# A change to a kernel

A Trainium2 kernel in Tile. Each change is traced through the code before it is run; then its result is given, and at the end why.

## The reference

~~~python
import jax, jax.numpy as jnp
from jax import lax
import numpy as np
D_MODEL = 1024
BATCH = 1
SEQ = 1024
DEPTH = 2
N_MIXERS = 2
HEAD_DIM = 64
N_Q_HEADS = D_MODEL // HEAD_DIM
N_KV_HEADS = N_Q_HEADS // 4
GROUP = N_Q_HEADS // N_KV_HEADS
Q_DIM = N_Q_HEADS * HEAD_DIM
KV_DIM = N_KV_HEADS * HEAD_DIM
QKV_DIM = Q_DIM + 2 * KV_DIM
WINDOW = 128
BLOCK = 128
ROT_DIM = HEAD_DIM // 4
ROPE_THETA = 500000.0
NEG_INF = -1e30
HGRN_DK = 128
HGRN_HEADS = D_MODEL // HGRN_DK
HGRN_DV = D_MODEL // HGRN_HEADS
CHUNK = 64
D_FF = 4 * D_MODEL
NORM_EPS = 1e-5
N_ATTN_LAYERS = (DEPTH + N_MIXERS - 1) // N_MIXERS
N_HGRN_LAYERS = DEPTH // N_MIXERS
kernel_name = "hybrid_swa_sink_hgrn2_sqrelu"
def rmsnorm(x, gain):
    xf = x.astype(jnp.float32)
    y = xf * lax.rsqrt(jnp.mean(jnp.square(xf), axis=-1, keepdims=True) + NORM_EPS)
    return (y * gain.astype(jnp.float32)).astype(x.dtype)
def rotary_tables(positions):
    inv_freq = ROPE_THETA ** (-jnp.arange(0, ROT_DIM, 2, dtype=jnp.float32) / ROT_DIM)
    ang = positions.astype(jnp.float32)[..., None] * inv_freq
    return jnp.cos(ang), jnp.sin(ang)
def apply_partial_rotary(x, cos, sin):
    half = ROT_DIM // 2
    cos = cos.astype(x.dtype)
    sin = sin.astype(x.dtype)
    x1 = x[..., :half]
    x2 = x[..., half:ROT_DIM]
    return jnp.concatenate([x1 * cos - x2 * sin, x2 * cos + x1 * sin, x[..., ROT_DIM:]], axis=-1)
def sliding_window_attention(h, positions, w_qkv, b_qkv, sinks, w_o):
    bsz, seq, _ = h.shape
    nb = seq // BLOCK
    qkv = h @ w_qkv + b_qkv
    q = qkv[..., :Q_DIM].reshape(bsz, seq, N_KV_HEADS, GROUP, HEAD_DIM)
    k = qkv[..., Q_DIM:Q_DIM + KV_DIM].reshape(bsz, seq, N_KV_HEADS, HEAD_DIM)
    v = qkv[..., Q_DIM + KV_DIM:].reshape(bsz, seq, N_KV_HEADS, HEAD_DIM)
    cos, sin = rotary_tables(positions)
    q = apply_partial_rotary(q, cos[:, :, None, None, :], sin[:, :, None, None, :])
    k = apply_partial_rotary(k, cos[:, :, None, :], sin[:, :, None, :])
    qb = q.reshape(bsz, nb, BLOCK, N_KV_HEADS, GROUP, HEAD_DIM)
    def band(t):
        tp = jnp.pad(t, ((0, 0), (BLOCK, 0), (0, 0), (0, 0)))
        tp = tp.reshape(bsz, nb + 1, BLOCK, N_KV_HEADS, HEAD_DIM)
        return jnp.concatenate([tp[:, :-1], tp[:, 1:]], axis=2)
    kb = band(k)
    vb = band(v)
    scores = jnp.einsum('bnqkgd,bnskd->bnkgqs', qb, kb).astype(jnp.float32) * (HEAD_DIM ** -0.5)
    qi = jnp.arange(BLOCK)[:, None]
    kj = jnp.arange(2 * BLOCK)[None, :]
    delta = qi + BLOCK - kj
    key_pos = jnp.arange(nb)[:, None, None] * BLOCK + kj[None] - BLOCK
    mask = (delta >= 0) & (delta < WINDOW) & (key_pos >= 0)
    scores = jnp.where(mask[None, :, None, None], scores, NEG_INF)
    sink = sinks.astype(jnp.float32).reshape(1, 1, N_KV_HEADS, GROUP, 1, 1)
    m = jnp.maximum(jnp.max(scores, axis=-1, keepdims=True), sink)
    e = jnp.exp(scores - m)
    probs = e / (jnp.sum(e, axis=-1, keepdims=True) + jnp.exp(sink - m))
    out = jnp.einsum('bnkgqs,bnskd->bnqkgd', probs.astype(vb.dtype), vb)
    return out.reshape(bsz, seq, Q_DIM) @ w_o
def hgrn2_recurrence(h, lower_bound, w_in, g_norm, w_o):
    bsz, seq, _ = h.shape
    nc = seq // CHUNK
    q, f, i, g = jnp.split(h @ w_in, 4, axis=-1)
    q = jax.nn.silu(q.astype(jnp.float32))
    lb = lower_bound.astype(jnp.float32)
    forget = lb + (1.0 - lb) * jax.nn.sigmoid(f.astype(jnp.float32))
    k = 1.0 - forget
    log_f = jnp.log(forget)
    def to_chunks(t, d):
        return t.reshape(bsz, nc, CHUNK, HGRN_HEADS, d).transpose(1, 0, 3, 2, 4)
    xs = (to_chunks(q, HGRN_DK), to_chunks(k, HGRN_DK),
          to_chunks(i.astype(jnp.float32), HGRN_DV), to_chunks(log_f, HGRN_DK))
    causal = jnp.tril(jnp.ones((CHUNK, CHUNK), dtype=bool))
    def chunk_step(state, inp):
        qc, kc, vc, lc = inp
        b = jnp.cumsum(lc, axis=2)
        o_inter = jnp.einsum('bhtd,bhde->bhte', qc * jnp.exp(b), state)
        diff = b[:, :, :, None, :] - b[:, :, None, :, :]
        decay = jnp.exp(jnp.where(causal[None, None, :, :, None], diff, -jnp.inf))
        scores = jnp.einsum('bhtd,bhtsd,bhsd->bhts', qc, decay, kc)
        o_intra = jnp.einsum('bhts,bhse->bhte', scores, vc)
        b_last = b[:, :, -1]
        new_state = jnp.exp(b_last)[..., None] * state + jnp.einsum(
            'bhsd,bhse->bhde', kc * jnp.exp(b_last[:, :, None, :] - b), vc)
        return new_state, o_inter + o_intra
    state0 = jnp.zeros((bsz, HGRN_HEADS, HGRN_DK, HGRN_DV), jnp.float32)
    _, o = lax.scan(chunk_step, state0, xs)
    o = o.transpose(1, 0, 3, 2, 4).reshape(bsz, seq, HGRN_HEADS * HGRN_DV)
    o = rmsnorm(o, g_norm) * jax.nn.silu(g.astype(jnp.float32))
    return o.astype(h.dtype) @ w_o
def sqrelu_mlp(h, w_up, w_down):
    return jnp.square(jax.nn.relu(h @ w_up)) @ w_down
def setup_inputs(seed: int = 0) -> dict:
    key = jax.random.key(seed)
    ks = jax.random.split(key, 16)
    f32 = jnp.float32
    def nrm(k, shape, scale):
        return jax.random.normal(k, shape, f32) * scale
    x = jax.random.normal(ks[0], (BATCH, SEQ, D_MODEL), f32)
    positions = jnp.broadcast_to(jnp.arange(SEQ, dtype=jnp.int32)[None, :], (BATCH, SEQ))
    return {
        "x": x,
        "positions": positions,
        "mix_norm": 1.0 + nrm(ks[1], (DEPTH, D_MODEL), 0.02),
        "mlp_norm": 1.0 + nrm(ks[2], (DEPTH, D_MODEL), 0.02),
        "final_norm": 1.0 + nrm(ks[3], (D_MODEL,), 0.02),
        "attn_w_qkv": nrm(ks[4], (N_ATTN_LAYERS, D_MODEL, QKV_DIM), D_MODEL ** -0.5),
        "attn_b_qkv": nrm(ks[5], (N_ATTN_LAYERS, QKV_DIM), 0.02),
        "attn_sinks": nrm(ks[6], (N_ATTN_LAYERS, N_Q_HEADS), 0.5),
        "attn_w_o": nrm(ks[7], (N_ATTN_LAYERS, Q_DIM, D_MODEL), Q_DIM ** -0.5),
        "hgrn_w_in": nrm(ks[8], (N_HGRN_LAYERS, D_MODEL, 4 * D_MODEL), D_MODEL ** -0.5),
        "hgrn_g_norm": 1.0 + nrm(ks[9], (N_HGRN_LAYERS, HGRN_HEADS * HGRN_DV), 0.02),
        "hgrn_w_o": nrm(ks[10], (N_HGRN_LAYERS, HGRN_HEADS * HGRN_DV, D_MODEL), D_MODEL ** -0.5),
        "hgrn_lower_bounds": nrm(ks[11], (DEPTH, HGRN_HEADS * HGRN_DK), 0.1),
        "mlp_w_up": nrm(ks[12], (DEPTH, D_MODEL, D_FF), D_MODEL ** -0.5),
        "mlp_w_down": nrm(ks[13], (DEPTH, D_FF, D_MODEL), D_FF ** -0.5),
    }
def reference(x, positions, mix_norm, mlp_norm, final_norm, attn_w_qkv, attn_b_qkv, attn_sinks,
              attn_w_o, hgrn_w_in, hgrn_g_norm, hgrn_w_o, hgrn_lower_bounds, mlp_w_up, mlp_w_down):
    lbs = jnp.cumsum(jax.nn.softmax(hgrn_lower_bounds.astype(jnp.float32), axis=0), axis=0)
    lbs = lbs - lbs[0:1]
    for layer in range(DEPTH):
        j = layer // N_MIXERS
        h = rmsnorm(x, mix_norm[layer])
        if layer % N_MIXERS == 0:
            y = sliding_window_attention(h, positions, attn_w_qkv[j], attn_b_qkv[j],
                                         attn_sinks[j], attn_w_o[j])
        else:
            y = hgrn2_recurrence(h, lbs[layer], hgrn_w_in[j], hgrn_g_norm[j], hgrn_w_o[j])
        x = x + y.astype(x.dtype)
        h = rmsnorm(x, mlp_norm[layer])
        x = x + sqrelu_mlp(h, mlp_w_up[layer], mlp_w_down[layer]).astype(x.dtype)
    return rmsnorm(x, final_norm)
_drawn_inputs = setup_inputs
def setup_inputs(seed=0):
    import zlib
    import numpy as np
    out = dict(_drawn_inputs(seed))
    spreads = {}
    factors = {'mix_norm': 4.24,
     'final_norm': 8.943,
     'attn_sinks': 37.87,
     'hgrn_g_norm': 22.663,
     'hgrn_lower_bounds': 8.0,
     'mlp_norm': 5.717}
    for name, (base, spread) in spreads.items():
        noise = np.random.default_rng([zlib.crc32(name.encode()), seed]).standard_normal(out[name].shape)
        drawn = base * np.exp(spread * noise) if base else spread * noise
        out[name] = __import__('jax').numpy.asarray(drawn.astype(out[name].dtype))
    for name, factor in factors.items():
        out[name] = (out[name] * factor).astype(out[name].dtype)
    return out
~~~

## The kernel

This version passes the check below. Parts that the changes do not touch are left out, as marked.

~~~python
import heapq
from contextlib import ExitStack
import numpy as np
import concourse.bass as bass
import concourse.tile as tile
from concourse import mybir
from concourse.masks import make_identity
F32 = mybir.dt.float32
F32R = mybir.dt.float32r
I32 = mybir.dt.int32
AF = mybir.ActivationFunctionType
ALU = mybir.AluOpType
AX = mybir.AxisListType
P = 128
T = 1024
D = 1024
KT = D // P
NH = 2
TH = T // NH
FF = 4096
MT = FF // P
# ... lines 22 to 25 left out
HD = 64
ROT = 16
NBLK = T // P
BPH = NBLK // NH
# ... lines 30 to 35 left out
CH = 64
# ... lines 37 to 52 left out
    def to_broadcast(self, shape):
        return self._then("to_broadcast", (shape,), {})
# ... lines 55 to 67 left out
        self.freed, self.previous, self.read = 0.0, None, {}
# ... lines 69 to 92 left out
class Op:
    __slots__ = ("ways", "tail", "bufs", "first", "before", "after", "banks", "table", "rank", "form", "index",
                 "wait", "ready", "engine", "begin", "end", "late", "then")
# ... lines 96 to 107 left out
READERS = {"ACT": "DVE", "DVE": "ACT"}
TABLES = {AF.Sqrt: "sqrt", AF.Sin: "sin", AF.Exp: "exp", AF.Tanh: "exp"}
WAIT = 0.5
FIRST = {"SP": 700.0, "PE": 850.0, "ACT": 700.0, "DVE": 800.0, "Pool": 800.0}
# ... lines 112 to 121 stand in the diff
    def tile(self, pool, bufs, shape, dtype, tag, name):
        return View(Buf(pool, bufs, shape, dtype, tag, name))
    def add(self, ways, outs, ins, tail=0.0, form=None, table=None):
        op = Op()
        op.ways, op.tail, op.form, op.table, op.index = ways, tail, form, table, len(self.ops)
        lead = self.lead
        if any(isinstance(v, View) and v.buf.tag == "p" for v in ins):
            lead = max(lead, EVACUATE)
        op.late = None
        op.rank, op.after, op.first = (len(self.ops) - lead, len(self.ops)), [], []
        before, bufs = set(), {}
# ... lines 133 to 142 left out
        op.bufs, op.before = list(bufs), list(before)
# ... lines 144 to 153 left out
    def forward(self):
        free_at, pending, ready, done, form, table = dict(FIRST), {}, {}, [], None, None
        slots, queue = {}, {}
        for key, bufs in self.tags.items():
# ... lines 158 to 173 left out
        for op in self.ops:
            op.wait, op.ready, op.engine = len(op.before) + len(op.bufs), 0.0, None
# ... lines 176 to 179 left out
        for key in self.tags:
            give(key)
        def better_elsewhere(op, e, t):
            waiting = sum(o.ways[e][1] for _, o in ready[e] if not o.engine and len(o.ways) == 1)
            for other, (_, cost) in op.ways.items():
                if other != e:
                    ahead = sum(o.ways[other][1] for r, o in ready.get(other, ()) if r < op.rank and not o.engine)
                    if max(t, free_at.get(other, 0.0)) + ahead + cost < t + op.ways[e][1] + WEIGH * waiting:
# ... lines 188 to 264 left out
        last = None
# ... lines 266 to 321 left out
class Net:
    def __init__(self, ctx, tc, io):
        self.nc, self.io = tc.nc, io
# ... lines 325 to 328 left out
        self.pp = ctx.enter_context(tc.tile_pool(name="ps", bufs=1, space=bass.MemoryType.PSUM))
        self.dram = ctx.enter_context(tc.tile_pool(name="dr", bufs=1, space=bass.MemoryType.DRAM))
        nc = self.nc
        self.par = self.const((P, N_PAR))
# ... lines 333 to 341 left out
        self.ident = self.const((P, P))
# ... lines 343 to 346 left out
        ps = self.psum(tag)
        for _ in range(n):
# ... lines 349 to 354 left out
    def a(self, dt=F32, shape=(P, TH)):
        return self.tile("a", BUFS["a"], shape, dt)
    def t(self, dt=F32, shape=(P, TH), tag="t"):
        return self.tile(tag, BUFS[tag], shape, dt)
    def psum(self, tag="p"):
        return self.tile(tag, BUFS[tag], (P, TH), F32, self.pp)
    def op(self, engine, fn, outs, ins, cost, *args, tail=0.0, form=None, table=None, **kw):
        self.s.add({engine: self.call(fn, *args, **kw) + (cost,)}, outs, ins, tail, form, table)
# ... lines 363 to 366 left out
    def keep(self, v):
        d = self.tile(f"d{self.n}", 1, (P, TH), F32, self.dram)
        self.dma(d, v, 4 * P * TH)
        return d
    def dma(self, out, in_, nbytes):
        self.op("SP", self.nc.sync.dma_start, [out], [in_], max(450.0, nbytes / 320.0), out, in_, tail=LOAD if isinstance(out, View) and out.buf.tag[0] != "d" else STORE)
# ... lines 373 to 388 left out
    def copy(self, out, in_, n=TH, engines=("ACT",), psum=True, more=0.0):
        ways = {"ACT": self.call(self.nc.scalar.copy, out, in_) + ((52 if psum else 94) + n * 0.834 + more,)}
        ways["DVE"] = self.call(self.nc.vector.tensor_copy, out, in_) + (70 + n * (1.04 if psum else 0.52),)
        self.s.add({e: ways[e] for e in engines}, [out], [in_])
    def tt(self, e, out, x, y, alu, n=TH, more=0.0):
        cost = {"DVE": 70 + n * 1.04 + more, "Pool": 147 + n * 2.105}
        engines = ("DVE",) if e == "any" else (e,)
        ways = {e: self.call(self.engine(e).tensor_tensor, out, x, y, alu) + (cost[e],) for e in engines}
        self.s.add(ways, [out], [x, y])
    def stt(self, out, x, scalar, y, op0, op1, n=TH, more=0.0):
        self.op("DVE", self.nc.vector.scalar_tensor_tensor, [out], [x, scalar, y], 70 + n * 1.04 + more + 60 * isinstance(scalar, View),
                out, x, scalar, y, op0, op1)
# ... lines 401 to 405 left out
    def mm(self, out, lhsT, rhs, start, stop, n=TH, rate=1.0, form="whole", late=(), **kw):
        cost = FULL.get(n, n / 2.25 + 4) if rate == 1.0 else n * rate / 2.4 + 4
        self.op("PE", self.nc.tensor.matmul, [out], [lhsT, rhs, *late], cost, out, lhsT, rhs, start=start, stop=stop, form=form, **kw)
    def mm3(self, out, w, x, start, stop, n=TH, **kw):
        (wh, wl), (xh, xl) = w, x
        self.mm(out, wh, xh, start, False, n, **kw)
        self.mm(out, wh, xl, False, False, n, **kw)
        self.mm(out, wl, xh, False, stop, n, **kw)
    def transpose(self, out, in_):
        self.op("PE", self.nc.tensor.transpose, [out], [in_, self.ident], 109, out, in_, self.ident, form="whole")
    def gain(self, which, kt):
        return self.par[:, which * KT + kt : which * KT + kt + 1]
    def raw(self, src):
# ... lines 419 to 428 stand in the diff
        self.s.lead = LEAD
        w = [self.weight_split(self.raw(src[:, c : c + TH])) for c in (0, TH)]
        self.s.lead = 0
        return w
    def blocks(self, w):
        return [(hi[:, c : c + P], lo[:, c : c + P]) for hi, lo in w for c in range(0, TH, P)]
    def split(self, src, new=None):
        hi, lo = ((new or self.a)(F32R) for _ in range(2))
        self.copy(hi, src, TH, psum=False)
        self.tt("any", lo, src, hi.bitcast(F32), ALU.subtract)
        return hi, lo
    def load_x(self, halves=range(NH)):
        self.x = self.x or [[None] * NH for _ in range(KT)]
        for hf in halves:
# ... lines 443 to 445 left out
    def sum_squares(self, tiles, n=TH):
        acc = None
        for x in tiles:
            sq = self.t()[:, :n]
            self.act(sq, x, AF.Square, n)
            if acc is not None:
                self.tt("any", acc, acc, sq, ALU.add, n)
            acc = sq if acc is None else acc
        return acc
    def token_rstd(self, acc, inner=1.0, outer=1.0, n=TH, keep=False, more=(), busy=(0, 0)):
        ps = self.psum("q")
        nb = n // P
        parts = [acc, *more]
        for i, z in enumerate(parts):
            for j in range(nb):
                first, last = (j == 0, j == nb - 1) if more else (True, True)
                self.mm(ps[:, j : j + 1], z[:, j * P : j * P + P], self.mean, i == 0 and first, i == len(parts) - 1 and last, P, 2,
                        skip_group_check=bool(more))
            if busy[i > 0]:
                self.warm(self.ident, busy[i > 0], "q", 217.0)
        v, y, z = (self.t(F32, (P, BPH), "sm")[:, :nb] for _ in range(3))
        self.ts("DVE", v, ps[:, :nb], inner, EPS, ALU.mult, ALU.add, 4)
        self.act(y, v, AF.Sqrt, 4)
        self.op("DVE", self.nc.vector.reciprocal, [y], [y], 100, y, y)
        self.tt("DVE", z, y, y, ALU.mult, 4)
        self.stt(z, v, -0.5 * outer, z, ALU.mult, ALU.mult, 4)
        if keep:
            y, r = self.const((P, BPH)), y
        else:
            r = y
        self.stt(y, z, 1.5 * outer, r, ALU.add, ALU.mult, 4)
        return y
    def lay_out(self):
        for v in (self.par, self.ones, self.ident, self.prev_mask, self.mean, self.eps, self.neg, *self.square[:1]):
            v.buf.handle()
        for tag in ("a", "t", "wr", "wh", "wl"):
# ... lines 482 to 490 stand in the diff
    def scaled(self, which, hf):
        h = []
        for kt in range(KT):
            x, gain = self.x[kt][hf], self.gain(which, kt)
            hi, lo = self.a(F32R), self.a(F32R)
# ... lines 496 to 502 stand in the diff
            r = self.t()
            self.act(r, c, AF.Relu)
            self.stt(r, c, 0.0, r, ALU.max, ALU.mult)
        else:
            on_dve = self.call(self.nc.vector.scalar_tensor_tensor, c, c, 0.0, c, ALU.max, ALU.mult)[0]
            steps = [self.call(self.nc.scalar.activation, c, c, func)[0] for func in (AF.Relu, AF.Square)]
            def on_act():
                for step in steps:
                    step()
            self.s.add({"ACT": (on_act, 2 * (94 + TH * 0.834) + 150), "DVE": (on_dve, 70 + TH * 1.04)}, [c], [c])
        self.hid[m, hf] = self.keep(r)
# ... lines 514 to 517 left out
    def weigh(self, hf):
        y = self.token_rstd(self.sum_squares([self.x[kt][hf] for kt in range(KT)]))
        self.tt("DVE", self.square[hf], y, y, ALU.mult, 4)
        self.spill(hf)
    def begin(self, which):
        self.b, self.u = {k: [] for k in range(1, 8)}, []
        for kt in range(KT):
# ... lines 525 to 528 left out
    def finish(self, which, upper_first=False, keep=False):
# ... lines 530 to 556 left out
        for j in range(HK):
            z = stored(j + HK)
            self.tt("any", z, z, t[j], ALU.subtract)
            x[4].append(self.split(z))
            if keep:
                self.u4.append(self.keep(z))
        return x
# ... lines 564 to 574 stand in the diff
        for j in range(HK):
            c = slice(j * P, j * P + P)
            self.mm3(ps, (w[0][:, c], w[1][:, c]), x[j], start and j == 0, j == HK - 1, n, **more)
    def strassen_weights(self, first, second, done=(), inner=()):
        self.s.lead = LEAD
# ... lines 580 to 585 left out
        order = [(1, a[0, 0]), (5, s1), (2, a[0, 1]), (6, s2), (3, s4), (7, s3), (4, a[1, 1])]
        order = [(name, z) for name, z in order if name not in done]
        own = {2: a[0, 1], 3: s4}
        for leaf, rows, names, places in inner:
            if rows:
                up, low = (z if isinstance(z, View) else own[z] if isinstance(z, int) else self.raw(z) for z in rows)
                upper, lower = self.t(tag="m"), self.t(tag="m")
                L, R = slice(0, 2 * P), slice(2 * P, TH)
# ... lines 594 to 602 left out
        self.s.lead = 0
        return w
    def inner_operands(self, own, kept, homes):
# ... lines 606 to 610 left out
        L, R = slice(0, 2 * P), slice(2 * P, TH)
# ... lines 612 to 615 left out
        def split(name, z):
            y = self.split(z, new if homes else self.t)
            x[name] = [tuple(v[:, c] for v in y) for c in (L, R)] if homes else self.put_by(y)
# ... lines 619 to 643 left out
    def inner_products(self, leaf, w, x, sums, steps):
        main, side = (self.psum()[:, : 2 * P] for _ in range(2))
        L, R = slice(0, 2 * P), slice(2 * P, TH)
# ... lines 647 to 649 left out
        for step in steps:
            for name in step:
                ps, tile, first, start, (i, c) = of[name]
                y = x[name]
                if len(y) == 2 and isinstance(y[0], View):
                    got = [self.t(F32R) for _ in y]
# ... lines 656 to 658 left out
                more = {} if start else {"skip_group_check": True}
# ... lines 660 to 664 left out
            more = yield
            while more:
                w, more = more, (yield)
    def pair_first(self, m):
        self.s.lead = LEAD
        up = self.io["up"][self.layer, m]
        w = [self.weight_split(self.raw(up[:, c : c + TH])) for c in (0, TH)]
        self.s.lead = 0
        main, own, u1 = self.psum("q"), self.psum(), self.t()
        self.product(main, w[0], self.b[1], True)
        self.copy(u1, main)
        self.product(own, w[1], self.b[2], True)
        self.tt("DVE", u1, own, u1, ALU.add)
        self.square_relu(m, 0, u1, False)
        return main
    def pair(self, m, x, leaves):
# ... lines 681 to 695 stand in the diff
            return z
        def leaf(i, steps):
            return self.inner_products(i, w, self.quarters[i], [z for _, z in self.sums[i][-2:]], steps)
# ... lines 699 to 717 stand in the diff
        between(1)
        self.product(main, w[6], x[6], False)
        u2 = read(main)
        if leaves:
# ... lines 722 to 742 left out
        if leaves and odd:
            next(z3)
        self.tt("any", p5, p5, u3, ALU.add)
        self.square_relu(m + half, 1, p5, False)
        if not leaves:
# ... lines 748 to 757 stand in the diff
                self.square_relu(n, 0, u, False)
        self.sums[4].append((m + half, u3))
        if last:
            next(z4)
# ... lines 762 to 764 left out
            for n, u in self.sums[3][-2:]:
                self.square_relu(n, 1, u, False)
            for n, u in self.sums[4][-2:]:
                self.square_relu(n, 0, u, False)
# ... lines 769 to 781 stand in the diff
        self.dma(z, self.hid[p + i * MT // 2, hf], 4 * P * TH)
        return z
    def operands(self, name, p, T, S, held=False):
        a = lambda i, k: self.raw(self.io["down"][self.layer, k, p, :, i])
        h = lambda i, hf: self.hidden(i, hf, p)
        def sum_of(tile, x, y, alu=ALU.subtract):
            self.tt("any", tile, x, y, alu)
# ... lines 789 to 792 left out
        elif name == 5:
            first, q00 = self.corner
# ... lines 795 to 810 left out
        got = self.split(w) if held else self.weight_split(w), self.split(x)
# ... lines 812 to 814 left out
    def down(self, cut):
        n, ahead = MT // 2, 2
        T, S, y = {}, {}, {}
        main = [self.psum("q") for _ in range(HK)]
        side = [self.psum() for m in range(HK)]
        def products(names, ps, ws, start, stop, tokens=slice(0, TH), ms=range(HK)):
            for p in ps:
                for name in names:
                    (wh, wl), (xh, xl) = ws[name, p]
# ... lines 824 to 830 stand in the diff
        def run_pass(names, held=0, kept=()):
            ws, todo = {}, list(range(n))
            for p in range(n):
                while todo and todo[0] <= p + ahead or (todo and todo[0] >= n - held and p >= n - held - 1):
# ... lines 835 to 840 left out
        def scaled_sum(hf, out, z, tokens=slice(0, TH)):
            k = tokens.stop - tokens.start
            u = self.t(tag="m")[:, :k]
            self.tt("DVE", u, z, self.r[hf][:, tokens], ALU.mult, k)
            part = out[:, tokens].only(tokens.start)
            self.tt("any", part, u, part, ALU.add, k)
        def residual(m, hf):
            z = self.a()
            self.dma(z, self.x[m][hf], 4 * P * TH)
            return z
# ... lines 851 to 863 left out
        for hf in range(NH):
            self.copy(self.r[hf], self.spread(self.square[hf], r=side[hf]))
        for m in range(HK):
            self.tt("DVE", y[0, 1, m], y[0, 1, m], y[1, 1, m], ALU.add)
        run_pass((7,))
        parts = [self.t() for _ in range(HK)]
        for m in range(HK):
# ... lines 871 to 890 stand in the diff
            scaled_sum(0, z, main[m])
            self.x[m + HK][0] = z
        if not cut:
            held = 4
# ... lines 895 to 915 left out
        self.op("DVE", self.nc.vector.tensor_copy, [posf], [pos], 100, posf, pos)
# ... lines 917 to 938 left out
        for cg in range(3):
# ... lines 940 to 951 left out
        half = ROT // 2
# ... lines 953 to 959 left out
        yc, ys = prod
# ... lines 961 to 974 left out
    def rows(self, g):
        lo, hi = slice(0, HD), slice(HD, P)
        return (hi, lo) if g % 2 else (lo, hi)
    def first_loads(self):
        ahead = []
# ... lines 980 to 986 stand in the diff
            self.op("PE", self.nc.tensor.transpose, [ps], [rows, self.ident], 109, ps[:, k * ROWS : k * ROWS + ROWS],
                    rows[:ROWS, k * P : k * P + P], self.ident[:ROWS, :ROWS], form="whole")
        self.copy(self.par, ps[:, :N_PAR], N_PAR)
        for kt in range(KT):
# ... lines 991 to 995 left out
        self.s.lead = 0
        return ahead
    def qkv(self, hf, h, r, ahead=()):
        blocks = range(hf * BPH, hf * BPH + BPH)
        for cg in range(3):
            ps = {n: self.psum() for n in blocks}
            for kt in range(KT):
# ... lines 1003 to 1009 stand in the diff
                    tok = slice((n % BPH) * P, (n % BPH) * P + P)
                    self.mm3(ps[n], (hh[:, tok], hl[:, tok]), w, kt == 0, kt == KT - 1)
                    if kt == KT - 1:
                        self.projected(cg, n, ps[n], r[:, n % BPH : n % BPH + 1])
# ... lines 1014 to 1039 left out
        for i, (first, end) in enumerate(K_SPANS):
# ... lines 1041 to 1051 left out
        blocks = range(hf * BPH, hf * BPH + BPH)
# ... lines 1053 to 1098 left out
        for jj, ps in enumerate(scores):
# ... lines 1100 to 1105 left out
        self.op("DVE", self.nc.vector.tensor_reduce, [mx], [m], 610, mx, m[:, :, : P + 1], AX.X, ALU.max, negate=True)
# ... lines 1107 to 1114 left out
        own, v = self.t(F32, (P, 4, P)), self.v[n // 2].only(n)[:, n % 2, g * HD : g * HD + HD]
# ... lines 1116 to 1142 left out
        ahead = self.first_loads()
# ... lines 1144 to 1184 left out
    def put_by(self, views):
        return [self.keep(v.bitcast(F32)) for v in views]
    def take_back(self, kept):
        views = [self.a(F32R) for _ in kept]
        for v, k in zip(views, kept):
            self.dma(v.bitcast(F32), k, 4 * P * TH)
        return views
    def two_first(self, which, e, x):
        self.s.lead = LEAD
        w = [self.weight_split(self.raw(self.io["win"][which[0], e][:, c : c + TH])) for c in (0, TH)]
        self.s.lead = 0
        main, own, y0 = self.psum(), self.psum(), self.t()
# ... lines 1197 to 1201 left out
    def two(self, which, e, x, out, begun=None):
        w = self.strassen_weights(*(self.io["win"][i, e] for i in which), (1, 2) if begun else ())
        main, y0 = begun or (self.psum(), self.t())
        side, own = self.psum(), begun or self.psum()
# ... lines 1206 to 1234 left out
        for hf in range(NH):
# ... lines 1236 to 1245 left out
        for hf in range(NH):
# ... lines 1247 to 1258 left out
    def recurrence(self, e, gates, totals, out):
        nc = self.nc
        NC = NH * BPH
# ... lines 1262 to 1265 left out
        later = lambda z, H: z.rearrange("p (n a h) -> p n a h", a=2, h=H)[:, :, 1]
        at = 0
        def level(lg, part, qs, ks, late):
            H = 1 << lg
# ... lines 1270 to 1274 left out
        def merge(lg, part):
            H = 1 << lg
# ... lines 1277 to 1283 left out
        own = self.psum("q").rearrange("p (c t) -> p c t", c=NC)
        part = part_of(self.psum("q"), 0)
        first = [self.t() for _ in range(NH)]
# ... lines 1287 to 1289 left out
        for hf, (q, k) in enumerate(zip(qs, ks)):
# ... lines 1291 to 1299 left out
        at, tot, qs, ks = self.double(1, qs, ks, tot, tots, at)
# ... lines 1301 to 1322 left out
        for hf in range(NH):
# ... lines 1324 to 1329 left out
        at, tot, qs, ks = self.double(CH, qs, ks, tot, tots, at)
        back = [self.back(gates[hf][i]) for hf in range(NH) for i in (4, 3)]
        yield
        state = None
        for hf, (q, k) in enumerate(zip(qs, ks)):
# ... lines 1335 to 1362 left out
            self.act(sq, o, AF.Square)
            if hf < len(totals):
                self.tt("any", totals[hf], totals[hf], sq, ALU.add)
            else:
# ... lines 1367 to 1375 stand in the diff
        self.dma(z, kept, 4 * P * TH)
        return z
    def double(self, H, qs, ks, tot, tots, at, apart=False):
        n, new, out = TH // (2 * H), [], ([], [])
        for hf in range(NH):
            tv = tot[hf].rearrange("p (n a) -> p n a", a=2)
            for i, z in enumerate((qs[hf], ks[hf])):
# ... lines 1383 to 1385 left out
                if apart:
                    self.copy(yv[:, :, i].only(i), zv[:, :, i], TH // 2, ("ACT",), False)
                    self.tt("any", yv[:, :, changed].only(changed), zv[:, :, changed], factor, ALU.mult, TH // 2)
                else:
                    self.tt("any", yv[:, :, changed], zv[:, :, changed], factor, ALU.mult, TH // 2)
                out[i].append(y)
# ... lines 1392 to 1411 stand in the diff
    def hgrn_first(self, layer):
        run(self.begin(layer))
        self.rs = [self.token_rstd(self.sum_squares([self.x[kt][0] for kt in range(KT)]), keep=True)]
        self.spill(0)
    def hgrn(self, layer):
        self.hgrn_constants()
        x, r = self.finish(layer, True), [self.a() for _ in range(NH)]
        begun = [self.two_first(which, 0, x) for which in ((0, 3), (1, 2))]
        self.rs.append(self.token_rstd(self.sum_squares([self.x[kt][1] for kt in range(KT)]), keep=True))
# ... lines 1421 to 1438 stand in the diff
        first, last = self.sum_squares(xs[HK:] + xs[: HK - 1], n), self.sum_squares(xs[HK - 1 : HK], n)
        ends = n < TH and tokens.stop == TH
        y = self.token_rstd(first, n=n, more=[last], busy=(3, 4) if ends else (0, 0))
        r, rs = self.spread(y, n), self.t()[:, :n]
        self.copy(rs, self.spread(y, n) if ends else r, n)
        self.s.lead = -200
        per = TH // n
        for k in range(0, KT, per):
            pair = self.a().rearrange("p (k t) -> p k t", k=per)
# ... lines 1448 to 1456 left out
        self.s.lead = 0
def run(pieces):
    for _ in pieces:
        pass
def interleave(main, other, n_main, n_other):
    done = 0
    for k, _ in enumerate(main):
# ... lines 1464 to 1467 left out
    before = iter(())
    for unit in units:
        for _ in range(n):
# ... lines 1471 to 1473 left out
        before = unit
    run(before)
def layout(i):
    f = np.ascontiguousarray
    col = lambda v: v.reshape(-1, P).T
    par = np.concatenate(
# ... lines 1480 to 1486 left out
    rows = [
# ... lines 1488 to 1490 left out
    return {
        "x": f(i["x"][0].reshape(NH, TH, KT, P).transpose(0, 2, 3, 1)),
        "par": f(np.concatenate([par, col(lb)], axis=1).reshape(P, -1, ROWS).transpose(2, 1, 0).reshape(ROWS, -1)),
        "pos": f(i["positions"][0].reshape(NBLK, P).T),
        "sinks": f(i["attn_sinks"][0]),
        "bqkv": f(bq[cols].reshape(3, TH)),
# ... lines 1497 to 1503 stand in the diff
def build(arrays, phases):
    import concourse.bacc as bacc
    nc = bacc.Bacc("TRN2", target_bir_lowering=False, num_devices=1)
    io = {
        k: nc.dram_tensor(f"in_{k}", a.shape, mybir.dt.from_np(a.dtype), kind="ExternalInput").ap()
        for k, a in arrays.items()
    }
    io["out"] = nc.dram_tensor("out", (NH, KT, P, TH), F32, kind="ExternalOutput").ap()
# ... lines 1512 to 1519 left out
    for hf, _ in net.mlp(False):
# ... lines 1521 to 1523 left out
    for hf, tokens in net.mlp(True):
# ... lines 1525 to 1532 left out
~~~

## The check

Each version is built for the chip and then run in the instruction-level simulator with its race detector on. The run must end, and the outputs must be finite and agree with the reference within bounds. A version can fail by a data race, a semaphore race, a deadlock, NaN or inf, wrong values, a read of memory that it has not written, or a refusal by the build. The simulator fills memory that was never written with NaN and refuses most reads of bytes that still belong to an earlier tile. Tile gives a tile its slot at its first write; tiles of one tag take their slots in the order in which the code first writes them, while other ready work may be reordered; a deadlock over slots is found when the kernel is built.

## Change 1, to the kernel above

~~~diff
--- before.py
+++ after.py
@@ -112,10 +112,14 @@
 TABLE, REUSE, PASSES = 1283.0, 200.0, 4
 FULL = {512: 227.3, 256: 119.8}
 LEAD = 100
-WARM = 10
+BEHIND = 120
+WARM = 11
 ROWS = 16
 EVACUATE = 100
 HK = KT // 2
+INNER = 2, 4
+FIRSTS = 2, 2
+ORDER, AHEAD, HELD = (1, 5, 2, 6, 3, 7, 4), 2, (3, 7, 4)
 class Schedule:
     def __init__(self):
         self.ops, self.tags, self.lead = [], {}, 0
@@ -419,10 +423,10 @@
         r = self.tile("wr", BUFS["wr"], (P, TH), F32)
         self.dma(r, src, 4 * P * TH)
         return r
-    def weight_split(self, z, first=0):
+    def weight_split(self, z, first=0, engines=("ACT",)):
         hi, lo = (self.tile(tag, BUFS[tag], (P, TH), F32R) for tag in ("wh", "wl"))
         c, n = slice(first, TH), TH - first
-        self.copy(hi[:, c], z[:, c], n, psum=False)
+        self.copy(hi[:, c], z[:, c], n, engines, False)
         self.tt("any", lo[:, c], z[:, c], hi[:, c].bitcast(F32), ALU.subtract, n)
         return hi, lo
     def weight(self, src):
@@ -482,9 +486,10 @@
             for k in range(BUFS[tag]):
                 self.pool.tile([P, TH], F32, tag=f"{tag}_{k}", name=f"{tag}_first{k}", bufs=1)
     def spread(self, y, n=TH, r=None):
-        r = (r or self.psum("q"))[:, :n]
+        own, r = r is None, (r or self.psum("q"))[:, :n]
+        more = {} if own else {"skip_group_check": True}
         for j in range(n // P):
-            self.mm(r[:, j * P : j * P + P], y[:, j : j + 1].to_broadcast([P, P]), self.ident, True, True, P, 4)
+            self.mm(r[:, j * P : j * P + P], y[:, j : j + 1].to_broadcast([P, P]), self.ident, own or j == 0, True, P, 4, **more)
         return r
     def rstd(self, acc, inner=1.0, outer=1.0, n=TH):
         return self.spread(self.token_rstd(acc, inner, outer, n), n)
@@ -496,7 +501,11 @@
             self.act(hi, x, AF.Copy, scale=gain)
             self.stt(lo, x, gain, hi.bitcast(F32), ALU.mult, ALU.subtract)
             h.append((hi, lo))
-        return h, self.token_rstd(self.sum_squares([self.x[kt][hf] for kt in range(KT)]))
+        total = self.sum_squares([self.x[kt][hf] for kt in range(KT)])
+        self.s.lead = 0 if hf else -BEHIND
+        r = self.token_rstd(total)
+        self.s.lead = 0
+        return h, r
     def square_relu(self, m, hf, c, psum):
         r = c
         if psum:
@@ -564,11 +573,13 @@
     def mlp_first(self, layer):
         self.layer, self.hid, self.y = layer, {}, {}
         yield from self.begin(2 + layer)
-        self.weigh(0)
+        if not layer:
+            self.weigh(0)
     def mlp_second(self):
-        self.first = [self.pair_first(m) for m in range(2)]
+        self.first = [self.pair_first(m) for m in range(FIRSTS[self.layer])]
         x = self.finish(2 + self.layer, keep=True)
-        self.weigh(1)
+        if not self.layer:
+            self.weigh(1)
         return x
     def product(self, ps, w, x, start, n=TH):
         more = {} if start else {"skip_group_check": True}
@@ -681,15 +692,16 @@
         up, half = self.io["up"][self.layer], MT // 2
         last, odd = m == half - 1, m % 2
         inner, four = [], ("12", "56", "73", "4")
+        if leaves and odd and m >= FIRSTS[self.layer]:
+            inner.append((2, (up[m - 1][:, TH:], 2), four, (1, 3, 5, 7)))
         if leaves and odd:
-            inner.append((2, (up[m - 1][:, TH:], 2), four, (1, 3, 5, 7)))
             inner.append((3, (self.fourth, 3), four if last else four[:2], (6, 9, 10, 11)))
             if last:
                 inner.append((4, (up[m - 1 + half][:, TH:], up[m + half][:, TH:]), four, (9, 11, 13, 15)))
-        elif leaves and m > 3:
+        elif leaves and m > INNER[self.layer] + 1:
             inner.append((4, (up[m - 2 + half][:, TH:], up[m - 1 + half][:, TH:]), four, (1, 3, 5, 7)))
             inner.append((3, (), four[2:], (2, 5)))
-        w = self.strassen_weights(up[m], up[m + half], (2, 3, 4) if leaves else (1, 2), inner)
+        w = self.strassen_weights(up[m], up[m + half], ((1, 2) if m < FIRSTS[self.layer] else ()) + ((2, 3, 4) if leaves else ()), inner)
         def read(ps):
             z = self.t()
             self.copy(z, ps)
@@ -699,19 +711,29 @@
         def between(k):
             for z in now[k]:
                 next(z)
-        main, side = self.psum("q") if leaves else self.first[m], self.psum("q")
+        begun = m < FIRSTS[self.layer]
+        main = self.first[m] if begun else self.psum("q")
+        side = self.psum() if m < FIRSTS[self.layer] - 2 else self.psum("q")
         now = [()] * 4
         if leaves:
-            self.product(main, w[1], x[1], True)
-            u1 = read(main)
-            self.sums[2].append((m, u1))
-            if odd:
+            if not begun:
+                self.product(main, w[1], x[1], True)
+                u1 = read(main)
+                self.sums[2].append((m, u1))
+            if odd and not begun:
                 z2 = leaf(2, ((1, 2), (6, 5), (7, 3), (4,)))
                 now = [[z2], [z2], [z2], [z2]]
-            elif m > 3:
+            elif m > INNER[self.layer] + 1:
                 z4, z3 = leaf(4, ((1, 2), (6, 5), (7, 3), (4,))), self.rest
                 z3.send(w)
                 now = [[z4, z3], [z4, z3], [z4], [z4]]
+        elif not begun:
+            own = self.psum()
+            self.product(main, w[1], x[1], True)
+            u1 = read(main)
+            self.product(own, w[2], x[2], True)
+            self.tt("DVE", u1, own, u1, ALU.add)
+            self.square_relu(m, 0, u1, False)
         between(0)
         self.product(side, w[5], x[5], True)
         p5 = read(side)
@@ -748,10 +770,10 @@
             self.product(main, w[4], x[4], False)
             self.square_relu(m + half, 0, main, True)
             return
-        if odd:
+        if odd and not begun:
             for n, u in self.sums[2][-2:]:
                 self.square_relu(n, 0, u, False)
-        elif m > 3:
+        elif m > INNER[self.layer] + 1:
             for n, u in self.sums[3][-3:-1]:
                 self.square_relu(n, 1, u, False)
             for n, u in self.sums[4][-2:]:
@@ -769,13 +791,16 @@
     def mlp(self, cut):
         x = self.mlp_second()
         for m in range(MT // 2):
-            if m == 2:
+            if m == INNER[self.layer]:
                 homes = iter(HOMES)
                 self.quarters = {2: self.inner_operands(self.b[2], self.u[HK:], homes),
                                  3: self.inner_operands(self.b[3], self.u3, None),
                                  4: self.inner_operands(self.b[4], self.u4, homes)}
                 self.sums, self.rows = {2: [], 3: [], 4: []}, {}
-            self.pair(m, x, m > 1)
+            self.pair(m, x, m >= INNER[self.layer])
+            if self.layer and m == 1:
+                self.weigh(0)
+                self.weigh(1)
         yield from self.down(cut)
     def hidden(self, i, hf, p):
         z = self.t()
@@ -824,7 +849,7 @@
                     for m in ms:
                         out = (main if name in (1, 6, 7, 4) else side)[m][:, tokens]
                         c = slice(m * P, m * P + P)
-                        more = {"skip_group_check": True} if name in (6, 7, 4) or not start else {}
+                        more = {"skip_group_check": True} if name in (6, 7, 4, 2, 3) or not start else {}
                         first = p == 0 and not more
                         self.mm3(out, (wh[:, c], wl[:, c]), (xh[:, tokens], xl[:, tokens]), first, p == stop,
                                  tokens.stop - tokens.start, **more)
@@ -871,20 +896,20 @@
             self.copy(parts[m], main[m])
         for m in range(HK):
             self.tt("DVE", y[1, 1, m], parts[m], y[1, 1, m], ALU.add)
-        for i in range(2):
-            for m in range(HK):
-                z = residual(m + (1 - i) * HK, 1)
-                scaled_sum(1, z, y[1 - i, 1, m])
-                self.x[m + (1 - i) * HK][1] = z
+        for m in range(HK):
+            z = residual(m + HK, 1)
+            scaled_sum(1, z, y[1, 1, m])
+            self.x[m + HK][1] = z
+        for m in range(HK):
+            self.copy(side[m], y[0, 0, m], psum=False)
         run_pass((2,))
-        parts = [self.t() for _ in range(HK)]
-        for m in range(HK):
-            self.copy(parts[m], side[m])
-        for m in range(HK):
-            self.tt("DVE", y[0, 0, m], parts[m], y[0, 0, m], ALU.add)
+        for m in range(HK):
             z = residual(m, 0)
-            scaled_sum(0, z, y[0, 0, m])
+            scaled_sum(0, z, side[m])
             self.x[m][0] = z
+        for m in range(HK):
+            self.copy(side[m], y[0, 1, m], psum=False)
+            self.x[m][1] = residual(m, 1)
         run_pass((4,))
         for m in range(HK):
             z = residual(m + HK, 0)
@@ -980,7 +1005,7 @@
         self.s.lead = LEAD
         self.x = [[None] * NH for _ in range(KT)]
         rows = self.t()
-        self.op("ACT", self.nc.scalar.dma_start, [rows], [self.io["par"]], 100, rows[:ROWS], self.io["par"], tail=1800.0)
+        self.op("ACT", self.nc.scalar.dma_start, [rows], [self.io["par"]], 100, rows[:ROWS], self.io["par"], tail=2900.0)
         ps = self.psum()
         n = N_PAR // ROWS
         for k in range(n):
@@ -1003,7 +1028,8 @@
                 self.s.lead = LEAD
                 c = kt % 2 * TH
                 known = cg == 0 and kt < len(ahead)
-                w = self.weight_split(ahead[kt] if known else self.raw(self.io["wqkv"][cg, kt // 2][:, c : c + TH]))
+                raw = ahead[kt] if known else self.raw(self.io["wqkv"][cg, kt // 2][:, c : c + TH])
+                w = self.weight_split(raw, engines=("ACT",) if kt or cg or hf else ("DVE",))
                 self.s.lead = 0
                 hh, hl = h[kt]
                 for n in blocks:
@@ -1367,9 +1393,7 @@
                 totals.append(self.a())
                 self.ts("Pool", totals[hf], sq, 1.0, None, ALU.mult)
             self.stt(g, o, self.gain(5, e), g, ALU.mult, ALU.mult)
-            keep = e < KT - 1
-            y = self.split(g, self.t if keep else None)
-            out[hf].append(self.put_by(y) if keep else y)
+            self.out_operands(e, hf, g, out)
             yield
     def back(self, kept):
         z = self.t()
@@ -1392,20 +1416,108 @@
             new.append(tots[hf][:, at : at + n].only(H))
             self.tt("DVE", new[hf], tv[:, :, 0], tv[:, :, 1], ALU.mult, n)
         return at + n, new, *out
-    def hgrn_out(self, hf, y, total):
-        r = self.t()
-        self.copy(r, self.rstd(total, 0.25, 0.25))
-        for m in range(KT):
-            w = self.blocks(self.weight(self.io["wg"][m]))
-            x = self.t()
-            self.dma(x, self.x[m][hf], 4 * P * TH)
-            ps = self.psum()
-            for kt in range(KT):
-                self.mm3(ps, w[kt], y[kt], kt == 0, kt == KT - 1)
-            z = self.t()
-            self.tt("DVE", z, ps, r, ALU.mult)
-            self.x[m][hf] = self.a()
-            self.tt("any", self.x[m][hf], x, z, ALU.add)
+    def out_operands(self, e, hf, g, x):
+        p, last = e % HK, e == KT - 1
+        def put(name, z):
+            y = self.split(z, self.a if last else self.t)
+            x[name].append(y if last else self.put_by(y))
+        if hf == 0:
+            put(1 if e < HK else 2, g)
+            self.beside = g
+        elif e < HK:
+            self.tt("any", self.beside, g, self.beside, ALU.subtract)
+            put(5, self.beside)
+            self.later.append((self.keep(self.beside), self.keep(g)))
+        else:
+            t, q = (self.back(z) for z in self.later[p])
+            self.tt("any", t, g, t, ALU.subtract)
+            put(6, t)
+            self.tt("any", self.beside, self.beside, t, ALU.subtract)
+            put(4, self.beside)
+            self.tt("any", q, g, q, ALU.subtract)
+            put(7, q)
+            put(3, g)
+    def out_weight(self, name, p, kept):
+        a = lambda i, k: self.io["wg"][k, p, :, i]
+        self.s.lead = LEAD
+        if name == 1:
+            z = kept[1, p] = self.raw(a(0, 0))
+        elif name == 5:
+            low, high, first = self.raw(a(1, 0)), self.a(), kept[1, p]
+            self.dma(high, a(1, 1), 4 * P * TH)
+            z = self.t(tag="m")
+            self.tt("any", z, low, high, ALU.add)
+            kept[4, p], kept[6, p], kept[7, p] = high, self.a(), self.a()
+            self.tt("any", kept[6, p], z, first, ALU.subtract)
+            self.tt("any", kept[7, p], first, low, ALU.subtract)
+        elif name == 2:
+            z = kept[3, p] = self.a()
+            self.dma(z, a(0, 1), 4 * P * TH)
+        elif name == 3:
+            z = kept[3, p]
+            self.tt("any", z, z, kept[6, p], ALU.subtract)
+        else:
+            z = kept[name, p]
+        w = self.split(z) if name in HELD else self.weight_split(z)
+        self.s.lead = 0
+        return w
+    def hgrn_out(self, x, totals):
+        kept, y, r = {}, {}, [self.a() for _ in range(NH)]
+        order = [(name, p) for name in ORDER for p in range(HK)]
+        ready = {}
+        def operand(name, p):
+            w = self.out_weight(name, p, kept)
+            z = x[name][p]
+            return w, self.take_back(z) if isinstance(z, list) else z
+        def products(name, bank, start, apart=False):
+            todo = order.index((name, 0))
+            for p in range(HK):
+                for q in order[: todo + p + 1 + AHEAD]:
+                    if q not in ready:
+                        ready[q] = operand(*q)
+            got = [ready[name, p] for p in range(HK)]
+            turns = [(p, m) for p in range(HK) for m in range(HK)]
+            more = {} if start else {"skip_group_check": True}
+            for p, m in sorted(turns, key=lambda k: k[1]) if apart else turns:
+                c, (w, z) = slice(m * P, m * P + P), got[p]
+                self.mm3(bank[m], (w[0][:, c], w[1][:, c]), z, start and p == 0, p == HK - 1, **more)
+        def scaled_sum(hf, m, z):
+            u, out = self.t(tag="m"), self.a()
+            self.tt("DVE", u, z, r[hf], ALU.mult)
+            self.dma(out, self.x[m][hf], 4 * P * TH)
+            self.tt("any", out, u, out, ALU.add)
+            self.x[m][hf] = out
+        for hf in range(NH):
+            self.copy(r[hf], self.rstd(totals[hf], 0.25, 0.25))
+        main, side = [self.psum() for _ in range(HK)], [self.psum("q") for _ in range(HK)]
+        p1, p5 = ([self.a() for _ in range(HK)] for _ in range(2))
+        products(1, main, True)
+        for m in range(HK):
+            self.copy(p1[m], main[m])
+        products(5, main, False)
+        for m in range(HK):
+            w, z = ready[2, 0]
+            self.mm(side[m], w[0][:, :P], z[0], True, True)
+            self.copy(side[m], p1[m], psum=False)
+            self.tt("DVE", p5[m], main[m], p1[m], ALU.subtract)
+        products(2, side, False)
+        for m in range(HK):
+            scaled_sum(0, m, side[m])
+        yield
+        products(6, main, False)
+        for m in range(HK):
+            self.copy(side[m], main[m])
+        products(3, side, False)
+        for m in range(HK):
+            scaled_sum(1, m, side[m])
+        products(7, main, False)
+        for m in range(HK):
+            self.tt("DVE", side[m], main[m], p5[m], ALU.subtract)
+            scaled_sum(1, m + HK, main[m])
+        products(4, side, False)
+        for m in range(HK):
+            scaled_sum(0, m + HK, side[m])
+        yield
     def spill(self, hf):
         for kt in range(KT):
             self.x[kt][hf] = self.keep(self.x[kt][hf])
@@ -1421,18 +1533,18 @@
         for y, z in zip(r, self.rs):
             self.copy(y, self.spread(z))
         self.spill(1)
-        ys, totals = [[], []], []
+        y, totals, self.later = {k: [] for k in range(1, 8)}, [], []
         before = iter(())
         for e in range(KT):
             got = []
             interleave(self.gates(e, x, self.rs, r, got, [None] * 2 if e else begun), before, 14, 13)
-            before = self.recurrence(e, got, totals, ys)
+            before = self.recurrence(e, got, totals, y)
         run(before)
-        for y in ys:
-            y[:-1] = [self.take_back(kept) for kept in y[:-1]]
-        self.hgrn_out(0, ys[0], totals[0])
-        run(self.mlp_first(layer))
-        self.hgrn_out(1, ys[1], totals[1])
+        first = self.mlp_first(layer)
+        for _ in self.hgrn_out(y, totals):
+            for _ in range(HK):
+                next(first)
+        run(first)
     def final(self, hf, tokens=slice(0, TH)):
         n = tokens.stop - tokens.start
         xs = [self.x[kt][hf][:, tokens].only(tokens.start) for kt in range(KT)]
@@ -1497,7 +1609,7 @@
         "wqkv": f(wq[:, cols].reshape(4, 2, P, 3, TH).transpose(3, 0, 2, 1, 4).reshape(3, 4, P, 2 * TH)),
         "wo": f(wo.reshape(KT, P, KT, P).transpose(2, 1, 0, 3).reshape(KT, P, KT * P)),
         "win": f(win.reshape(KT, P, 4, KT, P).transpose(2, 3, 1, 0, 4).reshape(4, KT, P, D)),
-        "wg": f(i["hgrn_w_o"][0].reshape(KT, P, KT, P).transpose(2, 1, 0, 3).reshape(KT, P, D)),
+        "wg": f(i["hgrn_w_o"][0].reshape(2, HK, P, 2, TH)),
         "up": f(i["mlp_w_up"].reshape(2, KT, P, MT, P).transpose(0, 3, 2, 1, 4).reshape(2, MT, P, KT * P)),
         "down": f(i["mlp_w_down"].reshape(2, 2, MT // 2, P, 2, TH)),
     }
~~~

### Trace

**Step 1. The diff in order.**
- Constants: `BEHIND`, `WARM` 10→11, `INNER = 2, 4`, `FIRSTS = 2, 2`, `ORDER`, `AHEAD`, `HELD`.
- `weight_split` gains `engines`.
- `spread` into a given bank starts only at `j == 0`.
- `scaled` lowers a priority.
- `mlp_first`/`mlp_second` skip `weigh` in layer 1; `mlp` calls both after `m == 1`.
- `pair` handles `m` not begun and not a leaf; leaves begin at `INNER`.
- `down`: names 2 and 3 lose their start flag; `side` is seeded by ScalarE.
- `first_loads` tail; first qkv split on DVE.
- `out_operands`, `out_weight`, `hgrn_out`: the output projection becomes a seven-product scheme; `wg` is laid out anew.
- `hgrn` interleaves `hgrn_out` with `mlp_first`.

**Step 2. `spread` with a given bank.** In `down` it writes `side[0]` and `side[1]`. At j=0 start is True: the bank's bits clear and columns 0..127 are written. At j=1..3 start is False, the bits there are clear, so each matmul overwrites and sets its own. All 512 columns end with bits set. With the old flags only columns 384..511 would have kept them. For a fresh bank `own` is True and nothing changes.

**Step 3. Seeding `side` in `down`.** Does pass 2 add onto `self.copy(side[m], y[0, 0, m], psum=False)`? The Trainium skill (PSUM) says ScalarE writes leave the bits alone and that a matmul without start adds where they are set. Banks 0 and 1 have them from step 2; banks 2 and 3 from the name 5 products, whose mm3 writes give columns their bits. With name 2 in the skip list, `first = p == 0 and not more` is False, so P1 + P2 forms. `scaled_sum(0, z, side[m])` takes one PSUM input on DVE, which is legal.

**Step 4. Pass 3.** Previously `x[m][1]` held residual plus scaled `y[0,1]`. Now it is the plain residual, and `side[m]` holds `y[0,1]`. Name 3 has no start, so the bank becomes y01 + P3; a later scaled sum of `side` would give the same total by linearity. The pass 3 call sits in left-out lines, unchanged by the diff. Seeding follows the reads of `side` in program order, and dependencies on the bank keep that order. Name 4 writes only `main`.

**Step 5. Algebra of the new projection.** Write A[i,k] for `wg[k, p, :, i]`, output half i and input half k. The host reshape `(2, HK, P, 2, TH)` gives row k*512+p*128+partition and column i*512+c, as needed. `a(i,k)` has shape (128, 512).
- Weights: 1 is A00; 5 is A10+A11; 6 is that minus A00; 7 is A00−A10; 2 is A01; 3 is A01−S2, with `kept[6,p]` not altered in between; 4 is A11.
- Operands, with e=0, hf=0: name 1 gets B00. At hf=1, `beside` = B01−B00 goes to name 5, and it and B01 are kept. At e=4, hf=0: name 2 gets B10. At hf=1: t = B11−(B01−B00) to name 6, B10−t to 4, B11−B01 to 7, B11 to 3.
- At e=7 p is 3, the last entry of lists 2, 3, 4, 6 and 7, left in SBUF; lists of kept tiles are told apart by `isinstance(z, list)`, and `split` returns a tuple.

**Step 6. Sums.** `main` is P1, copied to `p1`; then P1+P5, and `p5` = main−p1 = P5. `side` = P1+P2 gives (half 0, m). Then `main` = P1+P5+P6, copied to `side`, plus P3: (half 1, m). `main` plus P7 is (half 1, m+4). `side` = main−p5 plus P4 is (half 0, m+4). All four agree with Winograd's form. `self.beside` at m+4 uses B10−t, so the sign of P4 is right.

**Step 7. Bits of the new `side`.** Fresh "q" banks have unknown bits. `self.mm(side[m], w[0][:, :P], z[0], True, True)` writes all 512 columns and 128 partitions first, then the copy replaces the data. Is `ready[2, 0]` there? In `products(5)`, todo=4; at p=3 the slice is `order[:10]`, which includes (2,0) and (2,1). It is. Later seeds reuse the same banks, bits still set. `products(1, main, True)` starts at p=0 only.

**Step 8. Banks.** `main` takes four "p", `side` four "q"; `down` also holds four of each. The `rstd` banks are consumed before. `begin` interleaved with `hgrn_out` might want a bank, and `weigh(0)` would, but it is now skipped in layer 1. The body of `begin` is partly left out; with `weigh` gone no printed line in it takes PSUM.

**Step 9. Interleaving.** `hgrn_out` yields twice, so `next(first)` runs 8 times. At the first yield x[0..3][0] exist; at the second x[4..7][0] too. `begin` loops over 8 `kt`, on half 0. The yield places are left out, and with one per kt this matches exactly.

**Step 10. `pair` by hand.** Layer 0: FIRSTS 2 and INNER 2, so m=0,1 are begun and m≥2 leaves; conditions equal the old ones (`m > 3`). Layer 1: m=2 is not begun, done=(), so w holds all seven. `main` starts with product 1, `own` with product 2, u1 sum gives hidden m, as in `pair_first`; `main` then takes 6 on top. m=4: leaf, `sums[2]` gets it; m=5 odd opens leaf 2 on up[4]; m=6 > 5 opens leaf 4 with `self.rest` left by m=5. The sequence is the old one shifted by two.

**Step 11. Slots of "a".** Layer 1 keeps 16 x tiles until after m=1, beside operands 7×4×2 = 56: 72. Since `weigh`'s "t" and "q" tiles come after pair 0's, fewer than 72 slots could deadlock. `BUFS` is left out. Layer 0 at the leaves holds operands plus new tiles for the two leaves with homes, if `HOMES` adds new tiles; the lines that decide the count are left out. Leaves in layer 1 wait until m=4, after the spill. No contradiction shows.

**Step 12. "wr" and others.** `kept[1, p]` holds four "wr" tiles while (5,0) loads a fifth, so at least five are needed; the count is left out. Six "wh" splits precede the first matmul in code, but product 1's matmuls do not depend on name 5's, so slots free in turn. In `out_operands`, four "t" tiles (beside, g, t, q) plus two splits are live at once; unsettled but modest.

**Step 13. Small places.** The DVE split writes F32R in SBUF, legal. `copy(side[m], main[m])` on ScalarE is PSUM to PSUM, fp32, legal. `self.x[m][hf]` is a DRAM tile from `spill`, loaded before the add. `weigh` in layer 1 fills `self.square` before `down` reads it.

**Step 14. Weighing.** Algebra, indices and bits close. What remains is slot deadlock in "a", "wr" or "t", whose counts are not printed. The riskiest access is the matmul onto the ScalarE seed, closed by the full-width start matmul and by the `own or j == 0` flag. The forecast is a pass.

Verdict before the run: it passes the check (chance of passing: 80 in 100).

### Result

The version passed the check. It also gave the right result on a Trainium2 chip.

## Why change 1 passed

A near version gave wrong values:

~~~text
output 0 (1, 1024, 1024): relative error 4.020e-01 (under 2e-2 is asked for); farthest at (0, 295, 169): 2.79549503326416 for -29.81365966796875
~~~

From that version to this one (the hunks that bear on the fault; 12 others are left out):

~~~diff
--- before.py
+++ after.py
@@ -485,7 +487,8 @@
                 self.pool.tile([P, TH], F32, tag=f"{tag}_{k}", name=f"{tag}_first{k}", bufs=1)
     def spread(self, y, n=TH, r=None):
-        r = (r or self.psum("q"))[:, :n]
+        own, r = r is None, (r or self.psum("q"))[:, :n]
+        more = {} if own else {"skip_group_check": True}
         for j in range(n // P):
-            self.mm(r[:, j * P : j * P + P], y[:, j : j + 1].to_broadcast([P, P]), self.ident, True, True, P, 4)
+            self.mm(r[:, j * P : j * P + P], y[:, j : j + 1].to_broadcast([P, P]), self.ident, own or j == 0, True, P, 4, **more)
         return r
     def rstd(self, acc, inner=1.0, outer=1.0, n=TH):
@@ -1487,4 +1497,6 @@
         products(5, main, False)
         for m in range(HK):
+            w, z = ready[2, 0]
+            self.mm(side[m], w[0][:, :P], z[0], True, True)
             self.copy(side[m], p1[m], psum=False)
             self.tt("DVE", p5[m], main[m], p1[m], ALU.subtract)
~~~

The riskiest place is a matmul that must add onto data a compute engine copied into PSUM. The Trainium skill (PSUM) states the deciding rule: such copies leave the written bits alone, a start clears the bits of the whole bank on the quadrants it writes, and a matmul without start adds only where the bit is set.

In `down`, `side[0]` and `side[1]` pass through `spread`. With `own or j == 0`, only the first of four pieces clears bits, so all 512 columns stay set and the later seed from `y[0, 0, m]` or `y[0, 1, m]` is added to. In `hgrn_out` the fresh banks get `self.mm(side[m], w[0][:, :P], z[0], True, True)` before the seed `p1[m]`.

The near version lacks both lines. Its `spread` starts on every piece, leaving bits only on columns 384 to 511, so product 2 overwrites the seed elsewhere in those banks; its own writes then set the bits there, so a later product 3 would add. Its `hgrn_out` seeds banks with no full-width start before. The message's farthest error is at token 295, feature 169: half 0, column 295 (below 384), m = 1. That fits `side[1]`, and fits the projection as well. Both likely contribute; the run does not separate them, and neither was run alone.

The trace in hindsight. The forecast was right. Steps 2, 3 and 7 decided it: bits after `spread`, the seed in `down`, and the full-width matmul before the seed `p1[m]`. Recounted: `order[:10]` is 4+3+1+2 and ends at (2,1); two yields times four give eight `next(first)` calls; 56+16 is 72; six "wh" splits come first.

Steps 8, 9, 11 and 12 rested on left-out lines: the body of `begin`, its yields, and `BUFS`. The pass settles that no slot deadlock in "a", "wr" or "t" arises and that the eight calls fit. Step 7's unknown bits can be narrowed: a "q" bank last used by an own `spread` of 512 columns keeps them only on 384 to 511.

To carry over. When a change seeds a PSUM bank by an engine copy and then accumulates without start, find the last matmuls that set the bits on every column, and check that no later piecewise start in that bank cleared some of them.
